# A change to a kernel

A Trainium2 kernel in raw Bass. Each change is traced through the code before it is run; then its result is given, and at the end why.

## The inputs

From the reference program:

~~~python
D_MODEL = 1024
BATCH = 1
SEQ = 256
DEPTH = 1
D_MIX = D_MODEL
D_CONV = D_MIX // 2
CONV_GROUPS = 8
D_GLA = D_MIX - D_CONV
GLA_HEADS = 4
HEAD_V = D_GLA // GLA_HEADS
HEAD_K = HEAD_V // 2
D_GLA_K = GLA_HEADS * HEAD_K
GATE_RANK = 16
GATE_NORMALIZER = 16.0
CHUNK = 64
D_FF = 2816
CONV_WIDTH = 3
EPS = 1e-6
SPLIT_SIZES = (D_CONV, D_CONV, D_CONV,
               D_GLA_K, D_GLA_K, D_GLA, D_GLA,
               GATE_RANK, GATE_RANK)
D_IN = sum(SPLIT_SIZES)
DEPTH_2 = 2
HEAD_DIM = 64
N_HEADS_TOTAL = D_MODEL // HEAD_DIM
N_HEADS_FOX = N_HEADS_TOTAL // 2
N_HEADS_SB = N_HEADS_TOTAL - N_HEADS_FOX
N_HEADS_SWA = N_HEADS_TOTAL
N_KV_SWA = max(1, N_HEADS_SWA // 8)
WINDOW = 128
Q_BLOCK = 128
ROPE_THETA = 500000.0
ROPE_DIM = HEAD_DIM // 4
D_FF_2 = ((8 * D_MODEL // 3 + 127) // 128) * 128
N_EXPERTS = 8
TOP_K = 2
D_FF_EXPERT = 7 * D_MODEL // 2
D_PLE = 256
LN_EPS = 1e-5
N_EVEN = (DEPTH_2 + 1) // 2
N_ODD = DEPTH_2 // 2
DEEPNORM_ALPHA = (2.0 * DEPTH_2) ** 0.25
def setup_inputs(seed=0):
    out = dict(first_inputs(seed))
    for name, value in second_inputs(seed + 1).items():
        if name != "x":
            out[name + "_2"] = value
    return out
def setup_inputs(seed=0):
    import zlib
    import numpy as np
    out = dict(_drawn_inputs(seed))
    spreads = {}
    factors = {'gate_bias_fwd': 3.655, 'gate_bias_bwd': 3.135, 'c_sinks_2': 7.821, 'router_b_2': 6.476}
    for name, (base, spread) in spreads.items():
        noise = np.random.default_rng([zlib.crc32(name.encode()), seed]).standard_normal(out[name].shape)
        drawn = base * np.exp(spread * noise) if base else spread * noise
        out[name] = jnp.asarray(drawn.astype(out[name].dtype))
    for name, factor in factors.items():
        out[name] = (out[name] * factor).astype(out[name].dtype)
    return out
~~~

## The kernel

This version passes the check below. Parts that the changes do not touch are left out, as marked.

~~~python
# ... lines 1 to 3 stand in the diff
ALU = mybir.AluOpType
ACT = mybir.ActivationFunctionType
F32 = mybir.dt.float32
F32R = mybir.dt.float32r
I32 = mybir.dt.int32
BF16 = mybir.dt.bfloat16
U32 = mybir.dt.uint32
AX_X = mybir.AxisListType.X
P = 128
SEQ, D = 256, 1024
NT = SEQ // P
KD = D // P
NB = 512
RING = 4
# ... lines 18 to 24 left out
D_FF = 2816
KF = D_FF // P
KP = -(-D_FF // 512)
RMS_EPS, LN_EPS = 1e-6, 1e-5
# ... lines 29 to 42 left out
ALPHA = 4.0 ** 0.25
SB_SETS = 2
SCW = 3 * P
# ... lines 46 to 53 left out
    def project(m, k, n):
        return [wide(m, k, n0, min(NB, n - n0)) for n0 in range(0, n, NB)]
    def gated(m):
        out = []
        for n0 in range(0, D_FF, NB):
# ... lines 59 to 77 left out
def build(nc, a, out, upto="end"):
    weights = dict(
        w_in=a["w_in"][0], w_out=a["w_out"][0], w_up=a["w_up"][0], w_down=a["w_down"][0],
        ab_in=a["ab_w_in_2"][0], ab_out=a["ab_w_out_2"][0], ffn_up=a["ffn_w_gate_up_2"][0],
        ffn_down=a["ffn_w_down_2"][0], qkv=a["c_w_qkv_2"][0], c_out=a["c_w_out_2"][0],
# ... lines 83 to 89 left out
    phase, chunk0 = {}, {}
    c = b = 0
    for name, blocks in plan:
        phase[name], chunk0[name] = [], c
        for n0, n, pieces in blocks:
# ... lines 95 to 98 left out
    LOOPS = {"w_up": (5, NB), "ffn_up": (5, NB)}
    with ExitStack() as ctx:
# ... lines 101 to 121 left out
        def S(name):
            if name not in sems:
                sems[name] = ctx.enter_context(nc.semaphore(name))
            return sems[name]
# ... lines 126 to 132 left out
        ident = sb("ident", [P, P])
# ... lines 134 to 144 left out
        stat = sb("stat", [P, 16])
        bn = sb("bn", [P, NT, 2, 6])
# ... lines 147 to 152 left out
        (junk,) = layout(at_xt, ("junk", [P, NT, D], F32))
# ... lines 154 to 165 left out
        (ht_hi, ht_lo, ug, uv, cw, cw_rows) = layout(
            at_phase, ("ht_hi", [P, KF, SEQ], F32R), ("ht_lo", [P, KF, SEQ], F32R), ("ug", [P, 4, SEQ], F32),
            ("uv", [P, 4, SEQ], F32), ("cw", [P, 3, 2 * KF], F32), ("cw_rows", [2 * KF, 3, P], F32))
# ... lines 169 to 186 left out
        (sig, p_out) = layout(at_phase, ("sig", [P, 2, NT, NB], F32), ("p_out", [P, NT, D], F32))
# ... lines 188 to 196 left out
        psum = ctx.enter_context(nc.psum_tensor("psum", [P, 8, NB], F32))
        acc = [[psum[:, 2 * s + t, :] for t in range(NT)] for s in range(2)]
        scr = psum[:, 4:8, :]
        def sb_bank(g, u):
            return psum[:, 4 + 2 * (g % SB_SETS) + u, :]
        def sb_banks(g):
            b_ = 4 + 2 * (g % SB_SETS)
# ... lines 204 to 208 left out
        N_BEFORE_MOE = chunk0.get("moe", N_STATIC)
        R_ITEM = MOE_CHUNKS // RING
# ... lines 211 to 216 left out
        def split_loop(eng, name, body, me=None, unroll=False):
            bl = phase[name]
            if name in LOOPS and not unroll:
                trips, _ = LOOPS[name]
# ... lines 221 to 227 left out
                bl = bl[2 * trips:]
# ... lines 229 to 232 left out
        def sl(n0, n):
            return slice(n0, n0 + n) if isinstance(n0, int) else bass.ds(n0, n)
        def wait_used(eng, c, r=0):
# ... lines 236 to 241 stand in the diff
            wait_evacuated(eng, last_block(name))
            if len(phase[name]) > 1:
                wait_evacuated(eng, last_block(name) - 1)
        @block.sync
        def _(sp):
            for t in range(NT):
                sp.dma_start(x[:, t, :], a["x"][0, t * P:(t + 1) * P, :]).then_inc(S(f"x_landed{t}"), 16)
            def load(k, r, src, nk, n):
                sp.wait_ge(S("lo_ready"), k + 1 + RING * r)
# ... lines 251 to 261 left out
            if "moe" in live:
                def expert(e, r):
# ... lines 264 to 270 left out
                    for n0 in (0, NB):
                        k0 = 0
# ... lines 273 to 410 left out
        def _(act):
            me = Place()
            for s in range(2):
                act.sem_inc(S(f"acc_free{s}"), 1)
            def copy(o, i, func=ACT.Copy, **kw):
                return act.activation(o, i, func, **kw)
            def round_chunk(k, r, n):
                act.wait_ge(S(f"w_landed{k % RING}"), 16 * (k // RING + 1) + 16 * r)
                wait_used(act, k - RING + 1, r)
                copy(w_hi[:, k % RING, 0:n], w_raw[:, k % RING, 0:n]).then_inc(S("hi_ready"), 1)
            def round_to(c, r=0):
# ... lines 422 to 430 stand in the diff
                     scr[:, j, :].rearrange("p (k n) -> p k n", n=P)).then_inc(S("xt_hi_ready"), 1)
            def operand(m):
                for j in range(4):
                    turned(m, j)
            def evacuate(name, dst):
                def body(blocks, r):
                    for bb, cc, n0, n, ps in blocks:
                        round_to(cc + len(ps) + 2, r)
                        wait_used(act, cc + len(ps), r)
                        for t in range(NT):
                            i = copy(dst[:, t, sl(ncol(name, n0, r), n)], acc[bb % 2][t][:, 0:n])
                        i.then_inc(S(f"acc_free{bb % 2}"), 1)
                split_loop(act, name, body, me)
            def log_sigmoid_tail(o, z):
                copy(o, z, ACT.Abs)
                act.drain()
# ... lines 447 to 465 stand in the diff
            gc_b, lr_b, gv_b, qk_b, v_b, gb_b, go_b = phase["w_in"]
            def tokens_block(block_, o):
                bb, cc, _, n, ps = block_
                wait_used(act, cc + len(ps))
                for t in range(NT):
                    i = copy(p0[:, t, o:o + n], acc[bb % 2][t][:, 0:n])
# ... lines 472 to 479 stand in the diff
            round_to(2)
            for j in range(2, 4):
                turned(0, j)
# ... lines 483 to 486 left out
            act.drain().then_inc(S(f"acc_free{lr_b[0] % 2}"), 1)
# ... lines 488 to 520 left out
            copy(e2[:], scr[:, :, 0:SEQ], ACT.Square).then_inc(S("o_sq"), 1)
            act.wait_ge(S("o_ms"), 1)
            copy(ss8[:, 1, :], ss8[:, 0, :], ACT.Sqrt).then_inc(S("o_root"), 1)
            act.drain()
            copy(stat[:, 12:13], stat[:, 12:13], ACT.Silu)
            act.wait_ge(S("tile0_done"), 1)
            copy(p0[:, 0, O_GO:O_GO + D_HALF], acc[go_b[0] % 2][0], ACT.Silu).then_inc(S("go_ready"), 1)
            wait_used(act, go_b[1] + len(go_b[4]))
# ... lines 529 to 536 stand in the diff
                end = cv + (cv - cg)
                def middle_tap(h, u, bb):
                    for k in range(nc_):
                        ch = h * KF + 4 * j + k
# ... lines 541 to 544 left out
                if j:
                    act.wait_ge(S("ht_ready"), j)
                else:
                    act.wait_ge(S("cw_ready"), 1)
# ... lines 549 to 554 left out
                middle_tap(1, uv, bv)
# ... lines 556 to 568 stand in the diff
                    for t, (c0, c1) in enumerate(((0, P), (P, SCW))):
                        i = copy(probs[:, h, c0:c1], probs[:, h, c0:c1], ACT.Exp, bias=smx_[:, 1, t, h:h + 1],
                                 accum_out=smx_[:, 2, t, h:h + 1])
# ... lines 572 to 574 left out
            def turned_block(block_, dst, scale=1.0):
                bb, cc, _, _, ps = block_
                wait_used(act, cc + len(ps))
                copy(dst[:], acc_tall(bb % 2, 4), scale=scale).then_inc(S(f"acc_free{bb % 2}"), 1)
            def value_block(block_, dst):
                bb, cc, _, _, ps = block_
# ... lines 581 to 598 left out
            def fox_probs(half):
                act.wait_ge(S("fox_negm"), half + 1)
                for h in range(4 * half, 4 * half + 4):
                    for t, (c0, c1) in enumerate(((0, P), (P, SCW))):
                        copy(s_all[:, h, c0:c1], s_all[:, h, c0:c1], ACT.Exp, bias=smx[:, 1, t, h:h + 1],
                             accum_out=smx[:, 2, t, h:h + 1])
                    act.drain().then_inc(S("fox_p"), 1)
# ... lines 606 to 612 stand in the diff
                turned_block(qs_b, qs_t, DH ** -0.5)
# ... lines 614 to 634 left out
                round_to(c_ab + 17)
# ... lines 636 to 642 stand in the diff
                round_to(cv + 2)
                wait_used(act, cv)
                if j:
                    act.wait_ge(S("h_ready"), KP + j)
                copy(ug[:, 0:nc_, :], acc_tall(bg % 2, nc_), ACT.Silu).then_inc(S(f"acc_free{bg % 2}"), 1)
                round_to(cv + (cv - cg) + 2)
                act.wait_ge(S("h_ready"), KP + j + 1)
                copy(ht_hi[:, 4 * j:4 * j + nc_, :], uv[:, 0:nc_, :]).then_inc(S("ht_hi_ready"), 1)
            def round_p(i):
# ... lines 652 to 678 stand in the diff
                operand(7)
# ... lines 680 to 691 left out
                    softmax(g, (s_first, s_more)[g], smx2[:, g])
# ... lines 693 to 699 stand in the diff
            def take_item(n, k, r):
# ... lines 701 to 706 left out
            def item(i):
                c0, r = N_BEFORE_MOE, i * R_ITEM
# ... lines 709 to 724 left out
                for n in range(2):
# ... lines 726 to 728 left out
                    wait_used(act, c0 + end, r)
                    copy(ys_hi[:, n * NB:(n + 1) * NB], psum[:, 4 + n, :], scale=gslot[:, 0:1])\
                        .then_inc(S("ys_hi_ready"), 1)
                take_item(i + 1, k, r)
# ... lines 733 to 739 stand in the diff
                round_p(1)
# ... lines 741 to 746 left out
                with act.Fori(0, ITEMS) as i:
                    with act.If(i < n_items):
# ... lines 749 to 755 stand in the diff
        @block.vector
        def _(dve):
            me = Place()
            dve.sem_inc(S("lo_ready"), RING)
            TT, STT, TS = dve.tensor_tensor, dve.scalar_tensor_tensor, dve.tensor_scalar
            def split_chunk(k, r, n):
                dve.wait_ge(S("hi_ready"), k + 1 + RING * r)
                TT(w_lo[:, k % RING, 0:n], w_raw[:, k % RING, 0:n], w_hi[:, k % RING, 0:n].bitcast(F32), ALU.subtract)\
                    .then_inc(S("lo_ready"), 1)
            def round_to(c, r=0):
                while me.chunk < (c if me.looping else min(c, me.cap)):
                    split_chunk(me.chunk, r, CHUNK if me.looping else width[me.chunk])
                    me.chunk += 1
            def turned(m, j):
                dve.wait_ge(S("xt_hi_ready"), 4 * m + j + 1)
                o = (slice(None), slice(4 * (j % 2), 4 * (j % 2) + 4), slice((j // 2) * P, (j // 2 + 1) * P))
                TT(xt_lo[o], scr[:, j, :].rearrange("p (k n) -> p k n", n=P), xt_hi[o].bitcast(F32), ALU.subtract)\
                    .then_inc(S("xt_ready"), 1)
            def operand(m):
                for j in range(4):
                    turned(m, j)
# ... lines 777 to 833 stand in the diff
                    dve.drain()
                    STT(x[:, t, :], x[:, t, :], stat[:, 4 + t:5 + t], b_, ALU.mult, ALU.add)
                    dve.drain().then_inc(S("t_source"), 1)
                dve.sem_inc(S("gain_used"), 2)
            def follow(name):
                def body(blocks, r):
                    for bb, cc, n0, n, ps in blocks:
                        round_to(cc + len(ps) + 2, r)
                split_loop(dve, name, body, me)
            dve.memset(lrt[2 * RANK:2 * RANK + 1, :], 1.0).then_inc(S("lrt_ones"), 1)
            g = row(0)
# ... lines 845 to 852 stand in the diff
            dve.sem_inc(S("gain_used"), 1)
# ... lines 854 to 896 left out
            for step in range(3):
                for g in range(4):
                    src, dst = (step, step + 1) if g < 2 else (3 - step, 2 - step)
# ... lines 900 to 927 left out
            for t in range(NT):
                dve.wait_ge(S("go_ready"), t + 1)
                TT(heads(y[:, t, D_HALF:D]), o8[:, 4 * t:4 * t + 4, :].rearrange("p (a b) n -> p a b n", b=2),
# ... lines 931 to 938 stand in the diff
                def outer_taps(h, u, bb):
# ... lines 940 to 946 left out
                    dve.sem_inc(S(f"acc_free{bb % 2}"), 1)
                round_to(cv + 2)
                outer_taps(0, ug, bg)
                dve.sem_inc(S("gate_conv"), 1)
# ... lines 951 to 956 left out
            def split_h(q, j, nc_):
                dve.wait_ge(S("ht_hi_ready"), q + 1)
# ... lines 959 to 972 stand in the diff
                    TT(s_[:, h, :], scr[:, h % 4, 0:SCW], mask[:], ALU.add).then_inc(S("at_s"), 1)
# ... lines 974 to 1029 left out
            if "ab_in" in live:
# ... lines 1031 to 1076 left out
                for h in range(8):
                    dve.wait_ge(S("fox_t"), h + 1)
                    dve.tensor_copy(pt[:, h % 2, :], acc[va_b[0] % 2][h % 2][:, 0:SCW]).then_inc(S("fox_pt"), 1)
# ... lines 1080 to 1082 left out
                for t in range(NT):
                    TT(y[:, t, 0:FOX_W].rearrange("p (h n) -> p h n", n=DH),
                       acc[qa_b[0] % 2][t].rearrange("p (h n) -> p h n", n=DH),
                       smx[:, 3, t, :].unsqueeze(2).broadcast_to([P, 8, DH]), ALU.mult)
                    dve.drain().then_inc(S("t_source"), 1)
# ... lines 1088 to 1095 stand in the diff
                round_to(cv + (cv - cg) + 2)
                wait_evacuated(dve, bg)
                wait_used(dve, cv + (cv - cg))
                dve.drain()
                TT(uv[:, 0:nc_, :], ug[:, 0:nc_, :], acc_tall(bv % 2, nc_), ALU.mult).then_inc(S(f"acc_free{bv % 2}"), 1)
# ... lines 1101 to 1106 left out
            if "ffn_up" in live:
                operand(5)
# ... lines 1109 to 1133 stand in the diff
                dve.wait_ge(S("rope_landed"), 16)
                hd = p2[:, :, 0:SWA_V].rearrange("p t (h n) -> p t h n", n=DH)
# ... lines 1136 to 1154 left out
                    attended(g, smx2[:, g], g * 8 * DH)
# ... lines 1156 to 1163 stand in the diff
            def select(n):
# ... lines 1165 to 1174 left out
            def item(i):
                c0, r = N_BEFORE_MOE, i * R_ITEM
# ... lines 1177 to 1219 left out
            if "moe" in live:
# ... lines 1221 to 1302 left out
                me.cap = N_STATIC
# ... lines 1304 to 1310 stand in the diff
                ple(1, 10, r)
        @block.tensor
        def _(pe):
            pe.sem_inc(S("w_used"), RING)
            mm = pe.matmul
            def rows_chunk(bl, i, hi, lo, rc=0, between=None, tiles=(0, 1), mark="w_used"):
                bb, cc, n0, n, ps = bl
                k0, nk, _ = ps[i]
                kmax = ps[-1][0] + ps[-1][1] - 1
                slot = (cc + i) % RING
                pe.wait_ge(S("lo_ready"), RING + cc + i + 1 + RING * rc)
                for kk in range(nk):
                    k = k0 + kk
                    wh = w_hi[:, slot, kk * n:(kk + 1) * n]
                    wl = w_lo[:, slot, kk * n:(kk + 1) * n]
                    for t in tiles:
                        o = acc[bb % 2][t][:, 0:n]
                        mm(o, hi(k, t), wh, start=(k == 0), stop=False)
                        mm(o, hi(k, t), wl, start=False, stop=False)
                        m = mm(o, lo(k, t), wh, start=False, stop=(k == kmax))
                    if between:
                        between(k)
                if mark:
                    m.then_inc(S(mark), 1)
            def wait_acc(bb, r=0):
                pe.wait_ge(S(f"acc_free{bb % 2}"), bb // 2 + 1 + r)
            def products(bl, r, hi, lo, r4=None, used=None):
                ra = 0 if r4 is not None else r
                rc = r if r4 is None else r4
                wait_acc(bl[0], ra)
                for i, (k0, _, _) in enumerate(bl[4]):
# ... lines 1342 to 1347 stand in the diff
                slot = (cc + i) % RING
                pe.wait_ge(S("lo_ready"), RING + cc + i + 1 + RING * r)
                for kk in range(nk):
                    k = k0 + kk
                    for c_ in range(-(-n // P)):
                        w_ = min(P, n - c_ * P)
                        cols = slice(kk * n + c_ * P, kk * n + c_ * P + w_)
# ... lines 1355 to 1361 left out
            def products_t(bl, r):
                wait_acc(bl[0], r)
                for i in range(len(bl[4])):
                    cols_chunk(bl, i, r)
            xh = lambda k, t: xt_hi[:, k, t * P:(t + 1) * P]
            xl = lambda k, t: xt_lo[:, k, t * P:(t + 1) * P]
            hh = lambda k, t: ht_hi[:, k, t * P:(t + 1) * P]
            hl = lambda k, t: ht_lo[:, k, t * P:(t + 1) * P]
            def turn(o, i):
                return pe.transpose(o, i, ident[:])
# ... lines 1372 to 1378 stand in the diff
                    for k in range(4):
                        i = turn(scr[:, 2 * t + g, k * P:(k + 1) * P], src[:, t, (4 * g + k) * P:(4 * g + k + 1) * P])
                    i.then_inc(S("t_ready"), 1)
            def operand(m, src):
# ... lines 1383 to 1389 stand in the diff
                pe.wait_ge(S("xt_ready"), 4 * (m + 1))
            def project(name, hi, lo, used=None):
                split_loop(pe, name, lambda blocks, r: [products(b_, r, hi, lo, used=used) for b_ in blocks])
# ... lines 1393 to 1475 left out
            rows_chunk(go_b, 1, xh, xl, tiles=(0,), mark="tile0_done")
# ... lines 1477 to 1497 stand in the diff
                        pe.wait_ge(S("at_s"), 8 * q + h - 3 if h >= 4 else 8 * q)
                    b_ = scr[:, h % 4, :]
                    for t, (c0, c1) in enumerate(((0, P), (P, SCW))):
# ... lines 1501 to 1521 left out
            if "ab_in" in live:
# ... lines 1523 to 1623 left out
                        fox_pv(h - 1)
# ... lines 1625 to 1631 stand in the diff
                    for t in range(NT):
                        j = turn(scr[:, 3, k * SEQ + t * P:k * SEQ + (t + 1) * P], pn[:, t, k * P:(k + 1) * P])
                j.then_inc(S("p_t"), 1)
            if "ffn_up" in live:
                operand(5, x)
# ... lines 1637 to 1651 stand in the diff
                operand(7, x)
                project("qkv", xh, xl)
                pe.wait_ge(S("rotated"), 1)
                for j in range(3):
                    if j == 2:
                        pe.wait_ge(S("qk2_ready"), 1)
                    for f in range(4 if j < 2 else 2):
                        for t in range(NT):
                            src = p2[:, t, (4 * j + f) * P:(4 * j + f + 1) * P] if j < 2 else \
# ... lines 1661 to 1668 left out
                for g in range(2):
# ... lines 1670 to 1676 stand in the diff
                        m = mm(psum[:, b0 + k // 4, (k % 4) * P:(k % 4 + 1) * P], part[:, t, k * P:(k + 1) * P],
# ... lines 1678 to 1686 left out
            def item(i):
                c0, r = N_BEFORE_MOE, i * R_ITEM
# ... lines 1689 to 1800 left out
~~~

## The check

Each version is built for the chip and then run in the instruction-level simulator with its race detector on. The run must end, and the outputs must be finite and agree with the reference within bounds. A version can fail by a data race, a semaphore race, a deadlock, NaN or inf, wrong values, a read of memory that it has not written, or a refusal by the build. The simulator fills memory that was never written with NaN and refuses most reads of bytes that still belong to an earlier tile. The race detector takes semaphore waits and drains, with what follows from them, as order. Queue order serves between TensorE's matmuls and transposes, except in the row-tile case below; on another engine it does not order a compute instruction's write after an earlier compute instruction's read, whatever the distance. It also counts as data races, when nothing orders them, two engines on one PSUM bank and 32-partition quadrant, reads included; two matmuls from different row tiles of one tiling mode into one bank and quadrant; and two Pool instructions in which different Q7 cores both read or both write the same 16 partitions, the cores being counted from each operand's start partition. A wait on an engine's compute instruction covers its earlier compute instructions. Most reads of SBUF or PSUM bytes last written under another tensor's name are refused, padding included.

## Change 1, to the kernel above

~~~diff
--- before.py
+++ after.py
@@ -1,3 +1,4 @@
+import itertools
 from contextlib import ExitStack
 import concourse.bass as bass
 from concourse import mybir
@@ -236,6 +237,13 @@
             eng.wait_ge(S("w_used"), RING + c + RING * r)
         def wait_evacuated(eng, bb, r=0):
             eng.wait_ge(S(f"acc_free{bb % 2}"), bb // 2 + 2 + r)
+        BY_TILE = ("w_in", "w_out", "w_down", "ab_out", "ffn_down", "ple0", "c_out")
+        def wait_tile(eng, name, t):
+            _, cc, _, _, ps = phase[name][-1]
+            if t == 0:
+                eng.wait_ge(S("tile0_done"), BY_TILE.index(name) + 1)
+            else:
+                wait_used(eng, cc + len(ps))
         def last_block(name):
             return phase[name][-1][0]
         def wait_phase_evacuated(eng, name):
@@ -422,9 +430,13 @@
                 while me.chunk < (c if me.looping else min(c, me.cap)):
                     round_chunk(me.chunk, r, CHUNK if me.looping else width[me.chunk])
                     me.chunk += 1
-            def root(n):
-                act.wait_ge(S("ms_ready"), n + 1)
-                copy(stat[:, 2:4], stat[:, 0:2], ACT.Sqrt).then_inc(S("root_ready"), 1)
+            roots = itertools.count(1)
+            def root(tiles=slice(0, NT)):
+                act.wait_ge(S("ms_ready"), next(roots))
+                o = slice(2 + tiles.start, 2 + tiles.stop)
+                copy(stat[:, o], stat[:, tiles], ACT.Sqrt).then_inc(S("root_ready"), 1)
+            def root_tile(t):
+                root(slice(t, t + 1))
             def turned(m, j):
                 act.wait_ge(S("t_ready"), 4 * m + j + 1)
                 copy(xt_hi[:, 4 * (j % 2):4 * (j % 2) + 4, (j // 2) * P:(j // 2 + 1) * P],
@@ -447,19 +459,28 @@
                 copy(o, o, ACT.Exp, scale=-1.0)
                 act.drain()
                 return copy(o, o, ACT.Ln, bias=1.0)
+            def square(t, half, bb):
+                col = 8 + NT * half + t
+                copy(scr[:, 2, :], acc[bb % 2][t], ACT.Square, accum_out=stat[:, col:col + 1])
+                act.drain().then_inc(S("sq_ready"), 1)
             def squares(name):
-                for bb, cc, n0, n, ps in phase[name]:
-                    round_to(cc + len(ps) + 2)
-                    wait_used(act, cc + len(ps))
-                    for t in range(NT):
-                        col = 8 + NT * (n0 // NB) + t
-                        copy(y[:, t, n0:n0 + n], acc[bb % 2][t][:, 0:n], ACT.Square, accum_out=stat[:, col:col + 1])
-                    act.drain().then_inc(S("sq_ready"), 1)
-            def squares_x(ready):
-                for t in range(NT):
-                    ready(t)
-                    copy(junk[:, t, :], x[:, t, :], ACT.Square, accum_out=stat[:, 6 + t:7 + t])
-                    act.drain().then_inc(S("sq_ready"), 1)
+                act.drain()
+                copy(stat[:, 12:13], stat[:, 12:13], ACT.Sqrt)
+                (b0, c0, _, _, p0_), (b1, c1, _, _, p1_) = phase[name]
+                round_to(c0 + len(p0_) + 2)
+                wait_used(act, c0 + len(p0_))
+                for t in range(NT):
+                    square(t, 0, b0)
+                round_to(c1 + len(p1_) + 2)
+                for t in range(NT):
+                    wait_tile(act, name, t)
+                    square(t, 1, b1)
+                    root_tile(t)
+                    yield t
+            def square_x(t, out, ready):
+                ready(t)
+                copy(out[:, t, :], x[:, t, :], ACT.Square, accum_out=stat[:, 6 + t:7 + t])
+                act.drain().then_inc(S("sq_ready"), 1)
             def pace(name):
                 for bb, cc, n0, n, ps in phase[name]:
                     round_to(cc + len(ps) + 2)
@@ -472,8 +493,9 @@
                 i.then_inc(S(f"acc_free{bb % 2}"), 1)
             act.wait_ge(S("busy_ready"), 1)
             copy(stat[:, 12:13], busy_first[:, 0:1], ACT.Sqrt)
-            squares_x(lambda t: act.wait_ge(S(f"x_landed{t}"), 16))
-            root(0)
+            for t in range(NT):
+                square_x(t, junk, lambda t: act.wait_ge(S(f"x_landed{t}"), 16))
+            root()
             round_to(1)
             for j in range(2):
                 turned(0, j)
@@ -529,8 +551,12 @@
             copy(p0[:, 1, O_GO:O_GO + D_HALF], acc[go_b[0] % 2][1], ACT.Silu).then_inc(S("go_ready"), 1)
             act.drain().then_inc(S(f"acc_free{go_b[0] % 2}"), 1)
             operand(1)
-            squares("w_out")
-            root(1)
+            for t in squares("w_out"):
+                square_x(t, y, lambda t: act.wait_ge(S("x_tile"), t + 1))
+                root_tile(t)
+                if t == 0:
+                    for j in range(2):
+                        turned(2, j)
             def up_conv(blocks, r):
                 (bg, cg, n0, n, _), (bv, cv, _, _, _) = blocks
                 j, nc_ = n0 // NB, n // P
@@ -556,13 +582,13 @@
                 act.wait_ge(S("h_ready"), j + 1)
                 copy(ht_hi[:, 4 * j:4 * j + nc_, :], uv[:, 0:nc_, :]).then_inc(S("ht_hi_ready"), 1)
             if "w_up" in live:
-                squares_x(lambda t: act.wait_ge(S("x_tile"), t + 1))
-                root(2)
-                operand(2)
+                for j in range(2, 4):
+                    turned(2, j)
                 split_loop(act, "w_up", up_conv, me, unroll=True)
             if "w_down" in live:
-                squares("w_down")
-                root(3)
+                for t in squares("w_down"):
+                    if t == 0:
+                        turned(3, 0)
             def softmax(q, probs, smx_):
                 act.wait_ge(S("at_negm"), q + 1)
                 for h in range(8):
@@ -606,7 +632,8 @@
             if "ab_in" in live:
                 ks_b, qs_b, vs_b, fa_b, ka_b, qa_b, va_b = phase["ab_in"]
                 c_ab = chunk0["ab_in"]
-                operand(3)
+                for j in range(1, 4):
+                    turned(3, j)
                 round_to(c_ab + 4)
                 turned_block(ks_b, ks_t)
                 round_to(c_ab + 6)
@@ -636,7 +663,9 @@
             if "ab_out" in live:
                 operand(4)
                 pace("ab_out")
-                root(4)
+                root_tile(0)
+                turned(5, 0)
+                root_tile(1)
             def up_gated(blocks, r):
                 (bg, cg, n0, n, _), (bv, cv, _, _, _) = blocks
                 j, nc_ = n0 // NB, n // P
@@ -652,27 +681,51 @@
                 act.wait_ge(S("p_t"), i + 1)
                 copy(ppt_hi[:], scr[:, 3, :].rearrange("p (k n) -> p k n", n=SEQ)).then_inc(S("ppt_hi_ready"), 1)
             if "ffn_up" in live:
-                operand(5)
+                for j in range(1, 4):
+                    turned(5, j)
                 round_p(0)
                 split_loop(act, "ffn_up", up_gated, me, unroll=True)
             if "ffn_down" in live:
                 pace("ffn_down")
-                root(5)
+                root_tile(0)
             def ple(i, m, r=0):
                 blocks = phase[f"ple{i}"]
-                round_to(blocks[0][1] + RING, r)
-                for bb, cc, n0, n, ps in blocks[0:2]:
+                (q0, c0, _, _, s0), (q1, c1, _, _, s1) = blocks[2:4]
+                def projected(bb, cc, n0, n, ps):
                     wait_used(act, cc + len(ps), r)
                     for t in range(NT):
                         j = copy(p_out[:, t, n0:n0 + n], acc[bb % 2][t])
                     j.then_inc(S(f"acc_free{bb % 2}"), 1)
-                operand(m)
-                for q, (bb, cc, n0, n, ps) in enumerate(blocks[2:4]):
-                    round_to(cc + len(ps) + 2, r)
-                    wait_used(act, cc + len(ps), r)
-                    for t in range(NT):
-                        copy(sig[:, q, t, :], acc[bb % 2][t], ACT.Sigmoid).then_inc(S("sig_ready"), 1)
-                    act.drain().then_inc(S(f"acc_free{bb % 2}"), 1)
+                def gate(q, bb, t):
+                    j = copy(sig[:, q, t, :], acc[bb % 2][t], ACT.Sigmoid).then_inc(S("sig_ready"), 1)
+                if i:
+                    round_to(blocks[0][1] + RING, r)
+                    for block_ in blocks[0:2]:
+                        projected(*block_)
+                    operand(m)
+                else:
+                    turned(m, 0)
+                    turned(m, 1)
+                    root_tile(1)
+                    projected(*blocks[0])
+                    round_to(blocks[0][1] + 3, r)
+                    projected(*blocks[1])
+                    round_to(blocks[0][1] + 4, r)
+                    turned(m, 2)
+                    turned(m, 3)
+                round_to(c0 + len(s0) + 2, r)
+                wait_used(act, c0 + len(s0), r)
+                for t in range(NT):
+                    gate(0, q0, t)
+                act.drain().then_inc(S(f"acc_free{q0 % 2}"), 1)
+                round_to(c1 + len(s1) + 2, r)
+                for t in range(NT):
+                    if i == 0:
+                        wait_tile(act, "ple0", t)
+                    else:
+                        wait_used(act, c1 + len(s1), r)
+                    gate(1, q1, t)
+                act.drain().then_inc(S(f"acc_free{q1 % 2}"), 1)
             if "ple0" in live:
                 ple(0, 6)
             if "qkv" in live:
@@ -693,7 +746,9 @@
             if "c_out" in live:
                 operand(8)
                 pace("c_out")
-                root(6)
+                root_tile(0)
+                turned(9, 0)
+                root_tile(1)
             def rounds(k0, k1, r):
                 for k in range(k0, k1):
                     round_chunk(N_BEFORE_MOE + k, r, item_width(k))
@@ -733,7 +788,8 @@
             if "moe" in live:
                 act.wait_ge(S("rw_landed"), 16)
                 copy(rw_hi[:], rw[:]).then_inc(S("rw_hi_ready"), 1)
-                operand(9)
+                for j in range(1, 4):
+                    turned(9, j)
                 copy(xn_hi[:], x[:]).then_inc(S("xn_hi_ready"), 1)
                 act.wait_ge(S("logits"), 1)
                 copy(logit_rows[:], scr[0:N_EXP, 0, 0:SEQ]).then_inc(S("logit_rows_ready"), 1)
@@ -749,7 +805,7 @@
                         item(i)
                     act.end_ifs()
                 me.cap = N_STATIC
-                root(7)
+                root()
             if "ple1" in live:
                 me.chunk += RING
                 ple(1, 10, n_items * R_ITEM)
@@ -777,57 +833,89 @@
             def row(i):
                 dve.wait_ge(S(f"gain_landed{i % 2}"), 16 * (i // 2 + 1))
                 return gain[:, i % 2, :]
-            def inverse_root(n):
+            roots, squared = itertools.count(1), [0]
+            def inverse_root(tiles=slice(0, NT), meanwhile=None):
                 dve.drain().then_inc(S("ms_ready"), 1)
-                dve.wait_ge(S("root_ready"), n + 1)
-                dve.reciprocal(stat[:, 4:6], stat[:, 2:4])
-                dve.drain()
-            def rms_root(n):
-                TS(stat[:, 0:2], stat[:, 6:8], 1.0 / D, RMS_EPS, ALU.mult, ALU.add)
-                inverse_root(n)
-            def rms_before(n, i):
-                dve.wait_ge(S("sq_ready"), 2 * (n + 1))
-                rms_root(n)
+                if meanwhile:
+                    meanwhile()
+                dve.wait_ge(S("root_ready"), next(roots))
+                a_, o = (slice(k + tiles.start, k + tiles.stop) for k in (2, 4))
+                dve.reciprocal(stat[:, o], stat[:, a_])
+                dve.drain()
+            def wait_squares(n):
+                squared[0] += n
+                dve.wait_ge(S("sq_ready"), squared[0])
+            def rms_root(tiles=slice(0, NT), meanwhile=None):
+                TS(stat[:, tiles], stat[:, 6 + tiles.start:6 + tiles.stop], 1.0 / D, RMS_EPS, ALU.mult, ALU.add)
+                inverse_root(tiles, meanwhile)
+            def rms_before(t, i):
+                wait_squares(1)
+                rms_root(slice(t, t + 1))
                 g = row(i)
-                for t in range(NT):
-                    STT(y[:, t, :], x[:, t, :], stat[:, 4 + t:5 + t], g, ALU.mult, ALU.mult)
-                    dve.drain().then_inc(S("t_source"), 1)
+                STT(y[:, t, :], x[:, t, :], stat[:, 4 + t:5 + t], g, ALU.mult, ALU.mult)
+                dve.drain().then_inc(S("t_source"), 1)
+            def rms_after(i, name, done):
+                (b0, c0, _, _, p0_), (b1, c1, _, _, p1_) = phase[name]
+                g = row(i)
+                round_to(c0 + len(p0_) + 2)
+                wait_squares(NT)
+                for t in range(NT):
+                    TT(y[:, t, 0:NB], acc[b0 % 2][t], g[:, 0:NB], ALU.mult)
+                dve.drain().then_inc(S(f"acc_free{b0 % 2}"), 1)
+                round_to(c1 + len(p1_) + 2)
+                for t in range(NT):
+                    wait_squares(1)
+                    TT(stat[:, 6 + t:7 + t], stat[:, 8 + t:9 + t], stat[:, 10 + t:11 + t], ALU.add)
+                    dve.drain()
+                    def gained():
+                        k = TT(y[:, t, NB:D], acc[b1 % 2][t], g[:, NB:D], ALU.mult)
+                        if t == NT - 1:
+                            k.then_inc(S(f"acc_free{b1 % 2}"), 1)
+                    rms_root(slice(t, t + 1), gained)
+                    STT(x[:, t, :], y[:, t, :], stat[:, 4 + t:5 + t], x[:, t, :], ALU.mult, ALU.add)
+                    dve.drain().then_inc(S(done), 1)
+                    yield t
                 dve.sem_inc(S("gain_used"), 1)
-            def rms_after(n, i, name, done):
-                dve.wait_ge(S("sq_ready"), 2 * (n + 1))
-                TT(stat[:, 6:8], stat[:, 8:10], stat[:, 10:12], ALU.add)
-                dve.drain()
-                rms_root(n)
-                g = row(i)
-                for t in range(NT):
-                    for bb, _, n0, w_, _ in phase[name]:
-                        k = STT(y[:, t, n0:n0 + w_], acc[bb % 2][t], stat[:, 4 + t:5 + t], g[:, n0:n0 + w_], ALU.mult, ALU.mult)
-                        if t == NT - 1:
-                            k.then_inc(S(f"acc_free{bb % 2}"), 1)
-                    dve.drain()
-                    TT(x[:, t, :], x[:, t, :], y[:, t, :], ALU.add)
-                    dve.drain().then_inc(S(done), 1)
-                dve.sem_inc(S("gain_used"), 1)
-            def add_half(h, part):
+            def add_half(h, t, part):
                 cols = slice(h * NB, (h + 1) * NB)
-                for t in range(NT):
-                    k = STT(x[:, t, cols], x[:, t, cols], ALPHA, part(t), ALU.mult, ALU.add)
-                dve.drain()
-                for t in range(NT):
-                    dve.bn_stats(bn[:, t, h, :], x[:, t, cols])
-            def follow_add(name):
-                for bb, cc, n0, n, ps in phase[name]:
-                    round_to(cc + len(ps) + 2)
-                    wait_used(dve, cc + len(ps))
-                    add_half(n0 // NB, lambda t: acc[bb % 2][t])
-                    dve.sem_inc(S(f"acc_free{bb % 2}"), 1)
-            def layer_norm(n, i, src=x):
+                STT(x[:, t, cols], x[:, t, cols], ALPHA, part, ALU.mult, ALU.add)
+                dve.drain()
+                dve.bn_stats(bn[:, t, h, :], x[:, t, cols])
+            def normalize(t, i, src):
+                g, b_ = row(i), row(i + 1)
+                dve.drain()
+                dve.bn_aggr(stat[:, 8 + 2 * t:10 + 2 * t], bn[:, t, :, :])
+                dve.drain()
+                TS(stat[:, t:t + 1], stat[:, 9 + 2 * t:10 + 2 * t], LN_EPS, None, ALU.add)
+                def centred():
+                    STT(x[:, t, :], src[:, t, :], stat[:, 8 + 2 * t:9 + 2 * t], g, ALU.subtract, ALU.mult)
+                inverse_root(slice(t, t + 1), centred)
+                STT(x[:, t, :], x[:, t, :], stat[:, 4 + t:5 + t], b_, ALU.mult, ALU.add)
+                dve.drain().then_inc(S("t_source"), 1)
+            def follow_norm(name, i, between=None):
+                (b0, c0, _, _, p0_), (b1, c1, _, _, p1_) = phase[name]
+                round_to(c0 + len(p0_) + 2)
+                wait_used(dve, c0 + len(p0_))
+                for t in range(NT):
+                    add_half(0, t, acc[b0 % 2][t])
+                dve.drain().then_inc(S(f"acc_free{b0 % 2}"), 1)
+                round_to(c1 + len(p1_) + 2)
+                for t in range(NT):
+                    wait_tile(dve, name, t)
+                    add_half(1, t, acc[b1 % 2][t])
+                    if t == NT - 1:
+                        dve.drain().then_inc(S(f"acc_free{b1 % 2}"), 1)
+                        if between:
+                            between()
+                    normalize(t, i, x)
+                dve.sem_inc(S("gain_used"), 2)
+            def layer_norm(i, src):
                 dve.drain()
                 for t in range(NT):
                     dve.bn_aggr(stat[:, 8 + 2 * t:10 + 2 * t], bn[:, t, :, :])
                 dve.drain()
                 TS(stat[:, 0:2], stat[:, 9:12:2], LN_EPS, None, ALU.add)
-                inverse_root(n)
+                inverse_root()
                 g, b_ = row(i), row(i + 1)
                 for t in range(NT):
                     STT(x[:, t, :], src[:, t, :], stat[:, 8 + 2 * t:9 + 2 * t], g, ALU.subtract, ALU.mult)
@@ -845,8 +933,8 @@
             for t in range(NT):
                 dve.wait_ge(S(f"x_landed{t}"), 16)
                 TT(y[:, t, :], x[:, t, :], g, ALU.mult)
-            dve.wait_ge(S("sq_ready"), 2)
-            rms_root(0)
+            wait_squares(NT)
+            rms_root()
             for t in range(NT):
                 TS(y[:, t, :], y[:, t, :], stat[:, 4 + t:5 + t], None, ALU.mult)
                 dve.drain().then_inc(S("t_source"), 1)
@@ -931,8 +1019,9 @@
                    heads(p0[:, t, O_GO:O_GO + D_HALF]), ALU.mult)
                 dve.drain().then_inc(S("t_source"), 1)
             operand(1)
-            follow("w_out")
-            rms_after(1, 1, "w_out", "x_tile")
+            for t in rms_after(1, "w_out", "x_tile"):
+                rms_before(t, 2)
+            dve.sem_inc(S("gain_used"), 1)
             def up_conv(blocks, r):
                 (bg, cg, n0, n, _), (bv, cv, _, _, _) = blocks
                 j, nc_ = n0 // NB, n // P
@@ -959,14 +1048,14 @@
                 o = (slice(None), slice(4 * j, 4 * j + nc_))
                 TT(ht_lo[o], uv[:, 0:nc_, :], ht_hi[o].bitcast(F32), ALU.subtract).then_inc(S("ht_ready"), 1)
             if "w_up" in live:
-                rms_before(2, 2)
                 dve.wait_ge(S("cw_turned"), 1)
-                dve.tensor_copy(cw[:].rearrange("p j k -> p (j k)"), psum[:, 0, 0:3 * 2 * KF]).then_inc(S("cw_ready"), 1)
+                spare = 2 * (phase["w_out"][0][0] % 2)
+                dve.tensor_copy(cw[:].rearrange("p j k -> p (j k)"), psum[:, spare, 0:3 * 2 * KF]).then_inc(S("cw_ready"), 1)
                 operand(2)
                 split_loop(dve, "w_up", up_conv, me, unroll=True)
             if "w_down" in live:
-                follow("w_down")
-                rms_after(3, 3, "w_down", "t_source")
+                for _ in rms_after(3, "w_down", "t_source"):
+                    pass
             def masked_scores(q, s_, smx_, mask):
                 for h in range(8):
                     dve.wait_ge(S("at_qk"), 8 * q + h + 1)
@@ -1088,8 +1177,7 @@
                 round_to(c_ab + 17)
             if "ab_out" in live:
                 operand(4)
-                follow_add("ab_out")
-                layer_norm(4, 4)
+                follow_norm("ab_out", 4)
             def up_gated(blocks, r):
                 (bg, cg, n0, n, _), (bv, cv, _, _, _) = blocks
                 j, nc_ = n0 // NB, n // P
@@ -1109,25 +1197,31 @@
                 split_p(0)
                 split_loop(dve, "ffn_up", up_gated, me, unroll=True)
             if "ffn_down" in live:
-                follow_add("ffn_down")
-                layer_norm(5, 6)
+                follow_norm("ffn_down", 6, lambda: [turned(6, j) for j in range(2)])
             def ple(i, m, r=0):
                 blocks = phase[f"ple{i}"]
-                round_to(blocks[0][1] + RING, r)
-                operand(m)
+                if i:
+                    round_to(blocks[0][1] + RING, r)
+                    operand(m)
+                else:
+                    round_to(blocks[0][1] + 3, r)
+                    turned(m, 2)
+                    turned(m, 3)
+                    round_to(blocks[0][1] + 4, r)
                 for q, (bb, cc, n0, n, ps) in enumerate(blocks[2:4]):
                     round_to(cc + len(ps) + 2, r)
                     for t in range(NT):
                         dve.wait_ge(S("sig_ready"), 4 * i + 2 * q + t + 1)
                         TT(sig[:, q, t, :], sig[:, q, t, :], p_out[:, t, n0:n0 + n], ALU.mult)
                         dve.drain()
-                        TT(x[:, t, n0:n0 + n], x[:, t, n0:n0 + n], sig[:, q, t, :], ALU.add)
+                        k = TT(x[:, t, n0:n0 + n], x[:, t, n0:n0 + n], sig[:, q, t, :], ALU.add)
+                        if q and i == 0:
+                            dve.drain().then_inc(S("t_source"), 1)
                     dve.drain().then_inc(S("ple_added"), 1)
             if "ple0" in live:
                 ple(0, 6)
                 dve.sem_inc(S("ple_x"), 1)
             if "qkv" in live:
-                dve.sem_inc(S("t_source"), NT)
                 operand(7)
                 follow("qkv")
                 wait_phase_evacuated(dve, "qkv")
@@ -1156,8 +1250,7 @@
                 dve.sem_inc(S("t_source"), NT)
             if "c_out" in live:
                 operand(8)
-                follow_add("c_out")
-                layer_norm(6, 8)
+                follow_norm("c_out", 8)
             def splits(k0, k1, r):
                 for k in range(k0, k1):
                     split_chunk(N_BEFORE_MOE + k, r, item_width(k))
@@ -1304,7 +1397,7 @@
                 for t in range(NT):
                     for h in range(2):
                         dve.bn_stats(bn[:, t, h, :], y[:, t, h * NB:(h + 1) * NB])
-                layer_norm(7, 10, y)
+                layer_norm(10, y)
             if "ple1" in live:
                 r = n_items * R_ITEM
                 me.chunk += RING
@@ -1342,6 +1435,23 @@
                     if used:
                         used(k0)
                     rows_chunk(bl, i, hi, lo, rc)
+            def last_rows(name, hi, lo, used=None, rc=0):
+                bl = phase[name][-1]
+                n_late = 2
+                wait_acc(bl[0], 0)
+                for i, (k0, _, _) in enumerate(bl[4]):
+                    if used:
+                        used(k0)
+                    if i < len(bl[4]) - n_late:
+                        rows_chunk(bl, i, hi, lo, rc)
+                late = range(len(bl[4]) - n_late, len(bl[4]))
+                for i in late:
+                    rows_chunk(bl, i, hi, lo, rc, tiles=(0,), mark="tile0_done" if i == late[-1] else None)
+                for i in late:
+                    rows_chunk(bl, i, hi, lo, rc, tiles=(1,))
+            def project_by_tile(name, hi, lo, used=None):
+                products(phase[name][0], 0, hi, lo, used=used)
+                last_rows(name, hi, lo, used)
             def cols_chunk(bl, i, r=0):
                 bb, cc, n0, n, ps = bl
                 k0, nk, _ = ps[i]
@@ -1372,7 +1482,8 @@
             def keep_warm(n, bank=7, of=busy):
                 for _ in range(n):
                     mm(psum[:, bank, :], of[:, 0:P], of[:], start=True, stop=True)
-            BEFORE = (0, 10, 18, 24, 18, 28, 4, 14, 18, 28, 24)
+            BEFORE = (0, 10, 8, 0, 18, 0, 4, 0, 18, 0, 24)
+            BETWEEN = (0, 4, 14, 9, 4, 13, 4, 2, 4, 13, 4)
             def turn_tile(m, src, t):
                 pe.wait_ge(S("t_source"), NT * m + t + 1)
                 for g in range(2):
@@ -1383,7 +1494,7 @@
                 keep_warm(BEFORE[m], 3 if m == 1 else 7)
                 for t in range(NT):
                     if t:
-                        keep_warm(4)
+                        keep_warm(BETWEEN[m])
                     turn_tile(m, src, t)
                 if m not in (6, 10):
                     keep_warm(7, 3)
@@ -1477,21 +1588,22 @@
             rows_chunk(go_b, 1, xh, xl, tiles=(1,))
             wait_evacuated(pe, gb_b[0])
             operand(1, y)
-            project("w_out", xh, xl)
+            project_by_tile("w_out", xh, xl)
             def up(blocks, r):
                 for b_ in blocks:
                     products_t(b_, r)
             if "w_up" in live:
                 pe.wait_ge(S("cw_landed"), 16)
-                wait_phase_evacuated(pe, "w_out")
+                wait_evacuated(pe, phase["w_out"][0][0])
+                spare = 2 * (phase["w_out"][0][0] % 2)
                 for j in range(3):
-                    i = pe.transpose(psum[:, 0, j * 2 * KF:(j + 1) * 2 * KF], cw_rows[:, j, :], ident[0:2 * KF, 0:2 * KF])
+                    i = pe.transpose(psum[:, spare, j * 2 * KF:(j + 1) * 2 * KF], cw_rows[:, j, :], ident[0:2 * KF, 0:2 * KF])
                 i.then_inc(S("cw_turned"), 1)
                 operand(2, y)
                 pe.wait_ge(S("cw_ready"), 1)
                 split_loop(pe, "w_up", up)
             if "w_down" in live:
-                project("w_down", hh, hl, lambda k0: pe.wait_ge(S("ht_ready"), k0 // 4 + 1))
+                project_by_tile("w_down", hh, hl, lambda k0: pe.wait_ge(S("ht_ready"), k0 // 4 + 1))
             def scores(q, queries, keys):
                 for h in range(8):
                     if q or h >= 4:
@@ -1625,7 +1737,7 @@
                 fox_pv(7).then_inc(S("fox_o"), 1)
             if "ab_out" in live:
                 operand(4, y)
-                project("ab_out", xh, xl)
+                project_by_tile("ab_out", xh, xl)
             def turn_p(i):
                 pe.wait_ge(S("p_landed"), 16 * (i + 1))
                 for k in range(2):
@@ -1637,15 +1749,29 @@
                 turn_p(0)
                 split_loop(pe, "ffn_up", up)
             if "ffn_down" in live:
-                project("ffn_down", hh, hl, lambda k0: pe.wait_ge(S("ht_ready"), KP + k0 // 4 + 1))
+                project_by_tile("ffn_down", hh, hl, lambda k0: pe.wait_ge(S("ht_ready"), KP + k0 // 4 + 1))
             def ple(i, m, r=0):
                 ph = lambda k, t: ppt_hi[:, k, t * P:(t + 1) * P]
                 pl = lambda k, t: ppt_lo[:, k, t * P:(t + 1) * P]
-                for q in range(2):
-                    products(phase[f"ple{i}"][q], 0, ph, pl, r4=r)
-                operand(m, x)
-                for q in range(2):
-                    products(phase[f"ple{i}"][2 + q], 0, xh, xl, r4=r)
+                blocks = phase[f"ple{i}"]
+                products(blocks[0], 0, ph, pl, r4=r)
+                if i == 0:
+                    turn_tile(m, x, 0)
+                products(blocks[1], 0, ph, pl, r4=r)
+                if i:
+                    operand(m, x)
+                    for q in range(2):
+                        products(blocks[2 + q], 0, xh, xl, r4=r)
+                else:
+                    pe.wait_ge(S("xt_ready"), 4 * m + 2)
+                    wait_acc(blocks[2][0])
+                    rows_chunk(blocks[2], 0, xh, xl, tiles=(0,), mark=None)
+                    turn_tile(m, x, 1)
+                    rows_chunk(blocks[2], 1, xh, xl, tiles=(0,), mark=None)
+                    pe.wait_ge(S("xt_ready"), 4 * m + 4)
+                    for j in range(2):
+                        rows_chunk(blocks[2], j, xh, xl, tiles=(1,))
+                    last_rows("ple0", xh, xl)
             if "ple0" in live:
                 ple(0, 6)
             if "qkv" in live:
@@ -1670,7 +1796,7 @@
                     attend(g, (s_first, s_more)[g], lambda h, t: p2[:, t, SWA_V + g * DH:SWA_V + (g + 1) * DH], pt2)
             if "c_out" in live:
                 operand(8, y)
-                project("c_out", xh, xl)
+                project_by_tile("c_out", xh, xl)
             def gather(part, b0):
                 for k in range(KD):
                     for t in range(NT):
~~~

### Trace

1. The diff, hunk by hunk.
- Import of `itertools`. New `wait_tile`, on `tile0_done` or `w_used`.
- ACT `root` becomes counted and per tile (stat 0:4). `square` writes `scr[:, 2, :]` (bank 6). `squares` is a generator. `square_x` writes `junk` or `y`.
- ACT order around w_out, w_down, ab_out, ffn_down and c_out, with some `turned(m, j)` moved earlier.
- ACT `ple`: the i=0 path is split by tile.
- DVE: `wait_squares`, `rms_root`, `rms_before`, `rms_after`, `normalize`, `follow_norm`. The cw copy now reads bank `spare`. `ple` raises `t_source` itself.
- PE: `last_rows`, `project_by_tile`, `BEFORE`/`BETWEEN`, the cw transposes into `spare`, and the interleaved ple0.

2. `tile0_done`. w_in raises it once (`mark="tile0_done"`, value 1). `last_rows` raises it once each for w_out 2, w_down 3, ab_out 4, ffn_down 5, ple0 6 and c_out 7. `BY_TILE.index(name) + 1` gives the same numbers, and PE is the only incrementer.

3. `last_rows` with two chunks (w_out): tile 0 runs chunks 0 and 1 without `w_used`, then tile 1 runs both and marks each. `start=(k == 0)` fires once per tile, each tile in its own bank. With six chunks (w_down), chunks 0 to 3 do both tiles, and 4 and 5 are late. `w_used` still rises once per chunk.
Does withholding two marks starve the ring? Let C be the next phase's first chunk. `round_to(c1 + len(p1_) + 2)` ends at chunk C+1, and `wait_used(act, k - RING + 1)` there needs use through C-3. The late chunks are C-2 and C-1, so the need is met.

4. Squares count. ACT gives 2 at the start; w_out gives 2 (half 0), then `square(0,1)`, `square_x(0)`, `square(1,1)`, `square_x(1)`. DVE waits for 2, 4, 5, 6, 7, 8. w_down adds 2+1+1 on both sides.
Roots: start 1, w_out 4, w_down 2, ab_out 2, ffn_down 2 (the second inside ple0), c_out 2, after moe 1. Both engines advance in that order, so each wait meets its own increment.

5. w_out data. DVE multiplies `acc[b0 % 2][t]` only after both half-0 squares, so the two readers are ordered. For half 1, ACT squares tile 0 while PE writes tile 1 in the other bank. DVE's `gained` for tile 0 and ACT's square of tile 1 are again in different banks.
`square_x` writes `y[:, t, :]`. DVE last used that tile in the STT before the drain raising `x_tile`; `rms_before` rewrites it after `sq_ready`. Tile 1 of `y` is disjoint.
stat: half 0 puts tile t in 8+t and half 1 in 10+t, the columns summed. Column 6+t is read by the TS before `x_tile` and overwritten by ACT after it.

6. Bank 6 as scratch. Earlier readers are `turned(m, 2)` on ACT and DVE. PE matmuls wait `xt_ready`, and ACT squares after `w_used`, so those reads are done. The next PE write to bank 6 is tile 1's transpose, behind `t_source`, which DVE raises after the last square. `keep_warm` uses bank 7 or 3, never 6. An ACT fp32 write to PSUM is legal by the Trainium skill's PSUM page. Each square is followed by a drain, which orders the repeated writes.

7. The dummy `copy(stat[:, 12:13], stat[:, 12:13], ACT.Sqrt)`: can it see a negative? The printed writers are Sqrt, Silu (nonnegative for a nonnegative input) and Sqrt. `act.drain()` stands before each new one. Any writer of column 12 in omitted lines is not visible.

8. Early `turned` in w_out. ACT after tile 0 waits t_ready 9 and 10. PE must pass `wait_evacuated(pe, phase["w_out"][0][0])`; DVE raises that after half 0, before needing any half-1 square. PE then waits `t_source` 5, given by `rms_before(0, 2)`. That needs gain row 2 landed while row 1 is still in use: slot 0, freed by the first `gain_used`. The gain loader is omitted; the slot arithmetic permits the load.
No cycle. xt_hi tile 0 is overwritten after a t_ready that follows all w_out matmuls on PE.

9. `spare`. w_in has seven blocks, so w_out is 7 and 8; spare = 2, the bank of block 7. Its evacuation is awaited. DVE copies from bank 2, while `keep_warm(7, 3)` uses bank 3, also block 7's and freed. The first w_up block, 9, reuses bank 2 only after `cw_ready`.

10. `keep_warm(7, 3)` after operands 3, 5, 7 and 9. It follows the tile-1 `t_source`. In `rms_after` and `follow_norm` that comes after the last accumulator read; in ple0 it comes after `sig_ready` of the last gate. No open reader of bank 3 remains.

11. `follow_norm`. `add_half` drains between x and bn_stats. `normalize` drains, aggregates into 8+2t and 9+2t, drains, then TS. `inverse_root` drains before `ms_ready`, so ACT reads a finished column. `centred` is followed by the root wait, the reciprocal and a drain before the second STT. The `gain_used` increments come after drains. ACT's order `root_tile(0)`, `turned(5, 0)`, `root_tile(1)` needs only `t_source` 11, raised by normalize(0).

12. ple0 by hand, chunks C to C+5.
- PE runs block 0 (C already split; acc freed after ffn_down half 0), then waits `t_source` 13. DVE normalize(0) gives it with ACT `root_tile(0)`.
- PE turns tile 0. ACT does `turned(6,0)` and `turned(6,1)`, DVE follows in `between`, then normalize(1) meets ACT `root_tile(1)`.
- PE block 1 needs acc freed by DVE's drain, which stands before `between()`.
- PE waits xt_ready 26 and the acc freed by `projected(blocks[0])`. C+2 needs C-2 used, which is past. ACT rounds it and DVE splits it before `turned(m, 2)`.
- PE issues `turn_tile(m, x, 1)` before needing C+3. ACT rounds C+3 (needs C-1 used), then turns 2 and 3; DVE turns both and splits C+3. PE's chunk-1 wait is met.
- xt_ready 28, then tile 1 of both chunks. C+4 and C+5 need C and C+1 used; C+6 and C+7 need C+2 and C+3, which are not late.
No cycle. Tile-1 columns of xt are disjoint from those tile 0's matmuls read. `p_out` overlays `ht_hi`, but its writer waits for PE use of C, after ffn_down.

13. `t_source` after ple0. DVE raises it twice under `if q and i == 0`, to 15 and 16; the old `sem_inc(NT)` is gone. x tile 0 has both halves added by then. For i=1 nothing is raised, and the old order is kept.

14. c_out: ACT does `turned(9, 0)` before `rw_hi_ready`. Whether PE waits on that before `operand(9, x)` stands in omitted lines; no printed line shows such a wait. PE's place for operand(3) is likewise omitted.

15. Weighing. Counts, banks and ring positions all close. The riskiest new access is ACT's square of tile 0 beside PE's tile 1 matmuls, closed by `wait_tile` on `tile0_done` and by separate banks. Next is the ple0 interleave, closed by `turn_tile(m, x, 1)` standing before chunk C+3. What remains is the omitted order around operands 3 and 9. A pass is forecast.

Verdict before the run: it passes the check (chance of passing: 80 in 100).

### Result

The version passed the check. It also gave the right result on a Trainium2 chip.

## Why change 1 passed

A near version failed with a data race:

~~~text
PsumBankConflict: PSUM bank conflict (core 0): Activation READ(psum) and the earlier DVE READ(psum) both use PSUM bank 2, partitions 0-31, and nothing orders them: the earlier instruction is DVE instruction #70 and engine Activation is only synchronized with DVE instructions through #67.
Prior Instruction I-3157 : DVE TensorTensor wait:S[w_used]>=19 out=[dt.float32@y_53_set:[[2048, 128], [1, 512]]] in=[dt.float32@psum_set+1024:[[4096, 128], [1, 512]], dt.float32@gain_54_set+1024:[[2048, 128], [1, 512]]] op=AluOpType.mult 
[cut]
~~~

From that version to this one:

~~~diff
--- before.py
+++ after.py
@@ -706,6 +706,6 @@
                 else:
                     turned(m, 0)
+                    turned(m, 1)
                     root_tile(1)
-                    turned(m, 1)
                     projected(*blocks[0])
                     round_to(blocks[0][1] + 3, r)
@@ -846,7 +846,7 @@
                 squared[0] += n
                 dve.wait_ge(S("sq_ready"), squared[0])
-            def rms_root(tiles=slice(0, NT)):
+            def rms_root(tiles=slice(0, NT), meanwhile=None):
                 TS(stat[:, tiles], stat[:, 6 + tiles.start:6 + tiles.stop], 1.0 / D, RMS_EPS, ALU.mult, ALU.add)
-                inverse_root(tiles)
+                inverse_root(tiles, meanwhile)
             def rms_before(t, i):
                 wait_squares(1)
@@ -859,19 +859,18 @@
                 g = row(i)
                 round_to(c0 + len(p0_) + 2)
-                wait_used(dve, c0 + len(p0_))
+                wait_squares(NT)
                 for t in range(NT):
                     TT(y[:, t, 0:NB], acc[b0 % 2][t], g[:, 0:NB], ALU.mult)
-                wait_squares(NT)
                 dve.drain().then_inc(S(f"acc_free{b0 % 2}"), 1)
                 round_to(c1 + len(p1_) + 2)
                 for t in range(NT):
-                    wait_tile(dve, name, t)
-                    TT(y[:, t, NB:D], acc[b1 % 2][t], g[:, NB:D], ALU.mult)
                     wait_squares(1)
-                    if t == NT - 1:
-                        dve.drain().then_inc(S(f"acc_free{b1 % 2}"), 1)
                     TT(stat[:, 6 + t:7 + t], stat[:, 8 + t:9 + t], stat[:, 10 + t:11 + t], ALU.add)
                     dve.drain()
-                    rms_root(slice(t, t + 1))
+                    def gained():
+                        k = TT(y[:, t, NB:D], acc[b1 % 2][t], g[:, NB:D], ALU.mult)
+                        if t == NT - 1:
+                            k.then_inc(S(f"acc_free{b1 % 2}"), 1)
+                    rms_root(slice(t, t + 1), gained)
                     STT(x[:, t, :], y[:, t, :], stat[:, 4 + t:5 + t], x[:, t, :], ALU.mult, ALU.add)
                     dve.drain().then_inc(S(done), 1)
~~~

The easiest break is in `rms_after`, where ACT and DVE both read the `w_out` accumulators. ACT runs `copy(scr[:, 2, :], acc[bb % 2][t], ACT.Square, ...)`, and DVE multiplies the same bank by the gain.

Block 7 gives `acc[1][0]`, bank 2. The message's `psum_set+1024` is 1024 / 512 = 2, the same bank.

In this version `wait_squares(NT)` stands before the first `TT(y[:, t, 0:NB], acc[b0 % 2][t], ...)`. Its `sq_ready` increments follow `act.drain()`, so both half-0 squares have finished. For the second half, `wait_squares(1)` precedes `gained()`, and ACT does not read that tile's bank again in this phase.

The near version had only `wait_used(dve, c0 + len(p0_))` there, with `wait_squares(NT)` after the multiplies. The message shows that multiply with `wait:S[w_used]>=19`, unordered with an Activation read of bank 2. That wait orders DVE behind the matmuls, not against ACT. Its second half had the same form, `wait_tile` and then `TT`; no separate message shows that pair.

The rule comes from the check and the message: two engines in one PSUM bank and quadrant need an order, even when both read. The Trainium skill's PSUM page agrees, reporting `PSUM_COLLISION` for a ScalarE read with a VectorE read.

The trace in hindsight. The forecast was right. Step 5 decided it: "DVE multiplies `acc[b0 % 2][t]` only after both half-0 squares, so the two readers are ordered", which is exactly the order the near version lacked. Step 15 ranked ACT's square beside the tile-1 matmuls as riskiest; the run of the near version points to the ACT and DVE reads of one bank.

Step 7 (other writers of column 12), step 8 (the gain loader) and step 14 (the places of operands 3 and 9) rested on left-out lines. The passing run settles those doubts as far as the check goes, and the chip run gave the right result. Step 14 named no fault, only an open order.

To carry over. When a DVE read of a PSUM accumulator is moved earlier to overlap other work, check that every other engine's read of that bank and quadrant is still ordered against it, as `wait_squares(NT)` does here; a wait on the matmuls alone does not order ACT against DVE.
